# A change to a kernel

A Trainium2 kernel in Tile for eight cores. Each change is traced through the code before it is run; then its result is given, and at the end why.

## The inputs

From the reference program:

~~~python
D_MODEL = 1024
BATCH = 1
SEQ = 256
DEPTH = 2
HEAD_DIM = 64
N_HEADS = D_MODEL // HEAD_DIM
N_HEADS_MOBA = N_HEADS // 2
N_HEADS_DIL = N_HEADS - N_HEADS_MOBA
D_MOBA = N_HEADS_MOBA * HEAD_DIM
D_DIL = N_HEADS_DIL * HEAD_DIM
D_FF = 4 * D_MODEL
MOBA_BLOCK = 256
MOBA_TOPK = 3
MOBA_Q_BLOCK = 32
DILATED_CONFIGS = ((128, 1), (512, 4), (2048, 16))
DIL_Q_BLOCK = 64
ROPE_THETA = 10000.0
NORM_EPS = 1e-6
NEG_INF = -1e30
kernel_name = "hymba_moba_dilated_hybrid"
_drawn_inputs = setup_float32
def setup_float32(seed: int = 0) -> dict:
    key = jax.random.key(0)
    ks = jax.random.split(key, 10)
    f32 = jnp.float32
    return {
        "x": jax.random.normal(ks[0], (BATCH, SEQ, D_MODEL), f32),
        "attn_norm": 1.0 + 0.02 * jax.random.normal(ks[1], (DEPTH, D_MODEL), f32),
        "w_in": jax.random.normal(ks[2], (DEPTH, D_MODEL, 3 * D_MODEL), f32) * D_MODEL ** -0.5,
        "moba_out_norm": 1.0 + 0.02 * jax.random.normal(ks[3], (DEPTH, D_MOBA), f32),
        "dil_out_norm": 1.0 + 0.02 * jax.random.normal(ks[4], (DEPTH, D_DIL), f32),
        "w_out": jax.random.normal(ks[5], (DEPTH, D_MODEL, D_MODEL), f32) * (2 * D_MODEL) ** -0.5,
        "mlp_norm": 1.0 + 0.02 * jax.random.normal(ks[6], (DEPTH, D_MODEL), f32),
        "w_up": jax.random.normal(ks[7], (DEPTH, D_MODEL, D_FF), f32) * D_MODEL ** -0.5,
        "w_down": jax.random.normal(ks[8], (DEPTH, D_FF, D_MODEL), f32) * D_FF ** -0.5,
        "final_norm": 1.0 + 0.02 * jax.random.normal(ks[9], (D_MODEL,), f32),
    }
def setup_float32(seed=0):
    import zlib
    import numpy as np
    out = dict(_drawn_inputs(seed))
    spreads = {}
    factors = {}
    for name, (base, spread) in spreads.items():
        noise = np.random.default_rng([zlib.crc32(name.encode()), seed]).standard_normal(out[name].shape)
        drawn = base * np.exp(spread * noise) if base else spread * noise
        out[name] = __import__('jax').numpy.asarray(drawn.astype(out[name].dtype))
    for name, factor in factors.items():
        out[name] = (out[name] * factor).astype(out[name].dtype)
    return out
def setup_inputs():
    return {k: jnp.asarray(v).astype(jnp.bfloat16) for k, v in setup_float32(0).items()}
~~~

## The kernel

This version passes the check below. Parts that the changes do not touch are left out, as marked.

~~~python
import random
import numpy as np
import ml_dtypes
import concourse.bass as bass
from concourse import mybir
AF = mybir.ActivationFunctionType
ALU = mybir.AluOpType
BF = mybir.dt.bfloat16
F32 = mybir.dt.float32
AX = mybir.AxisListType
C8 = ("core_a", "core_b", "hbm")
C4 = ("core_b", "hbm")
SEQ, D, HD, DEPTH = 256, 1024, 64, 2
EPS = 1e-6
NEG = -1e30
PECOL = 0.0005
FILL = 0.7
def input_shard_spec():
    return {
        "w_in": (None, None, "core_a"),
        "mlp_norm": (None, C8),
        "moba_out_norm": (None, C4),
        "dil_out_norm": (None, C4),
        "final_norm": (C8,),
        "w_out": (None, None, C8),
        "w_up": (None, None, C8),
        "w_down": (None, C8, None),
    }
def _tables():
    ident = np.eye(128, dtype=np.float32)
# ... lines 31 to 33 left out
    rope = np.stack([cos, cos, sin, -sin], axis=1).reshape(2, 128, 4, 32).transpose(1, 0, 2, 3)
    d = (np.arange(128)[:, None] + 128) - np.arange(256)[None, :]
    moba = np.where(d >= 0, 0.0, NEG)
    mult = (d <= 128).astype(np.int64) + (d % 4 == 0) + (d % 16 == 0)
    mult = np.where(d >= 0, mult, 0)
# ... lines 39 to 49 left out
class Sched:
    def __init__(self):
        self.window = 0.06
        self.tag = "start"
        self.offset = {}
        self.ops = []
        self.nvb = 0
        self.bank_of = {}
    def bank(self):
        self.nvb += 1
        return self.nvb - 1
    def add(self, alts, fn, deps=(), banks=(), kind="op"):
        o = Op()
        o.alts = [alts] if isinstance(alts, tuple) else list(alts)
        o.fn, o.banks, o.kind = fn, tuple(banks), kind
        o.stream = self.tag
        o.deps = [d for d in deps if d is not None]
        o.idx = len(self.ops)
        o.succ = []
        o.est = 0.0
        for d in o.deps:
            d.succ.append(o)
        self.ops.append(o)
        return o
    @staticmethod
    def lat(a, b_eng):
        if a.kind == "load":
            return 0.45
        if a.kind == "xfer":
            return 0.35
        if a.kind == "trig":
            return 0.45
        if a.eng == b_eng:
            return 0.0 if a.eng == "PE" else 0.08
        return 0.24 if a.eng == "PE" else 0.15
    def run(self, nbanks=7):
        ops = self.ops
        for o in ops:
            o.eng = o.alts[0][0]
        for o in reversed(ops):
            m = 0.0
# ... lines 91 to 96 left out
        for o in ops:
            for b in o.banks:
                users.setdefault(b, set()).add(o.idx)
        left = {b: set(u) for b, u in users.items()}
        free_at = [0.0] * nbanks
        owner = [None] * nbanks
        bank_of = {}
        eng_free = {}
        ndep = {o.idx: len(o.deps) for o in ops}
        ready = [o for o in ops if not o.deps]
        order = []
        while ready:
# ... lines 109 to 111 left out
            for o in ready:
                need = [b for b in o.banks if b not in bank_of]
                if len(need) > len(freebanks):
                    continue
                tb = freebanks[len(need) - 1][0] if need else 0.0
                for eng, dur in o.alts:
                    t = max(eng_free.get(eng, 0.0), tb, o.est)
                    for d in o.deps:
                        t = max(t, d.end + self.lat(d, eng))
                    cand.append((t, dur, eng, o))
            if not cand:
                raise RuntimeError("bank deadlock")
            t0, _, e0, _ = min(cand, key=lambda c: (c[0], -c[3].rank))
            best = min(
                (c for c in cand if c[2] == e0 and c[0] <= t0 + self.window),
                key=lambda c: -c[3].rank,
            )
            t, dur, eng, o = best
            if len(o.alts) > 1:
                t, dur, eng, o = min((c for c in cand if c[3] is o), key=lambda c: c[0] + c[1])
            o.start, o.end, o.eng = t, t + dur, eng
            for b in o.banks:
                if b not in bank_of:
                    i = min((free_at[i], i) for i in range(nbanks) if owner[i] is None)[1]
                    owner[i] = b
                    bank_of[b] = i
                left[b].discard(o.idx)
                if not left[b]:
                    i = bank_of[b]
                    owner[i] = None
                    free_at[i] = o.end + 0.15
# ... lines 143 to 150 left out
        self.bank_of = bank_of
        self.order = sorted(order, key=lambda o: (o.start, o.idx))
        return max(o.end for o in ops)
def kernel(tc, ins, outs):
# ... lines 155 to 158 left out
    cb_d = nc.inline_tensor(cb_np, name="const_bf")
    rope_d = nc.inline_tensor(rope_np.reshape(128, 256), name="const_rope")
    mask_d = nc.inline_tensor(mask_np.reshape(256, 256), name="const_mask")
    sel_d = nc.inline_tensor(sel_np.reshape(14, 5).astype(ml_dtypes.bfloat16), name="const_sel")
    sc = Sched()
    with tc.sbuf_pool(name="sb", bufs=1) as sb, tc.psum_pool(name="ps", bufs=1) as ps:
        def st(shape, dt, name):
            return sb.tile(shape, dt, name=name)
        bank_tiles = [ps.tile([128, 512], F32, name=f"bank{i}") for i in range(8)]
        def B(vb, n=512, off=0, parts=slice(0, 128)):
            return bank_tiles[sc.bank_of[vb]][parts, off:off + n]
        cb = st([128, 129], BF, "cb")
        ident = cb[:, 0:128]
# ... lines 172 to 175 left out
        xf = [st([128, 1024], BF, f"xf{h}") for h in range(2)]
        xr = [st([128, 128], BF, f"xr{h}") for h in range(2)]
        w_in = [st([128, 8, 3, 128], BF, f"w_in{l}") for l in range(DEPTH)]
        w_out = [st([128, 8, 128], BF, f"w_out{l}") for l in range(DEPTH)]
        w_up = [st([128, 8, 512], BF, f"w_up{l}") for l in range(DEPTH)]
        w_dn = [st([128, 4, 1024], BF, f"w_dn{l}") for l in range(DEPTH)]
        rope_s = st([128, 2, 4, 32], F32, "rope_s")
        mask = st([128, 256], F32, "mask")
        idf = st([128, 128], F32, "idf")
        gfin = st([128, 128], BF, "gfin")
        eps = st([128, 1], F32, "eps")
        g0 = st([128, 8], F32, "g0")
        g = st([128, 5], F32, "g")
        tab = [st([128, 4, 4, 32], F32, f"tab{h}") for h in range(2)]
        nc.scalar.preload_act_table_set("natural_log_exp_and_others")
        pid = nc.sync.partition_id()
        nc.scalar.dma_start(out=xf[0][:], in_=ins["x"][0, 0:128, :])
        nc.scalar.dma_start(out=g0r[:], in_=ins["attn_norm"][0, :].rearrange("(r c) -> r c", r=8))
        nc.scalar.dma_start(out=cb[:], in_=cb_d[:])
        nc.scalar.dma_start(out=rope_s[:], in_=rope_d[:, :].rearrange("p (a b c) -> p a b c", a=2, b=4))
        nc.vector.memset(eps[:], EPS)
        warm = st([128, 256], BF, "warm")
        nc.vector.memset(warm[:], 0.0)
        def filler(n):
            nc.tensor.matmul(bank_tiles[7][:, 0:n], lhsT=warm[:, 0:128], rhs=warm[:, 0:n], start=True, stop=True)
        RX, SX = {}, {}
        for l in range(DEPTH):
# ... lines 203 to 212 left out
        kT = [st([64, 2, 256], BF, f"kT{l}") for l in range(DEPTH)]
        V = [[st([128, 2, 2, 32], BF, f"V{l}{h}") for h in range(2)] for l in range(DEPTH)]
        def mm(n, fn, deps, banks, f32=False):
            return sc.add(("PE", n * PECOL * (4 if f32 else 1) + 0.003), fn, deps, banks)
        def copy_like(out_, in_, n, deps, banks, scale=None, psum=True, only=None):
            ptr = scale is not None
            ta = 0.06 + 0.00083 * n + (0.093 if ptr else 0)
            tv = 0.065 + (0.00104 * n if psum else 0.0006 * n) + (0.06 if ptr else 0)
            alts = [("ACT", ta), ("DVE", tv)]
            if only:
                alts = [a for a in alts if a[0] == only]
            def fn(eng):
                if eng == "ACT":
                    return nc.scalar.activation(out_(), in_(), AF.Copy, scale=scale if ptr else 1.0)
                if ptr:
                    return nc.vector.tensor_scalar(out=out_(), in0=in_(), scalar1=scale, scalar2=None, op0=ALU.mult)
                return nc.vector.tensor_copy(out=out_(), in_=in_())
            return sc.add(alts, fn, deps, banks)
        def load(dur, fn, deps=()):
            return sc.add(("DMA", dur), fn, deps, kind="load")
        def bcast(dst, src, deps, dur, mode):
            s = sems.pop()
            def fn(eng):
                kw = {"repeat": "R p f -> S p R f"} if mode == "g" else {"rearrange": "R p S f -> S p R f"}
                inc = cc.remote_dma_broadcast_einops(dst[:], src[:], remote_sem=s, **kw)
                cc.wait_inc(s, inc, acquire=[dst[:]])
            trig = sc.add(("POOL", 0.08), fn, deps, kind="trig")
            return sc.add(("DMA", dur), None, [trig], kind="xfer")
        def rstd(parts_view, n, cols, name, deps):
            tot = st([128, cols], F32, name + "t")
            lnv = st([128, cols], F32, name + "l")
            r = st([128, cols], F32, name + "r")
            a = sc.add(("DVE", 0.09), lambda e: nc.vector.reduce_sum(out=tot[:], in_=parts_view(), axis=AX.X), deps)
            b = sc.add(("ACT", 0.2), lambda e: nc.scalar.activation(lnv[:], tot[:], AF.Ln, bias=eps[:], scale=1.0 / n), [a])
            c = sc.add(("ACT", 0.11), lambda e: nc.scalar.activation(r[:], lnv[:], AF.Exp, scale=-0.5), [b])
            return r, c
        def dyn_in(l, s0, s1, k0, k1):
            def fn(e):
                for s in range(s0, s1):
                    i = nc.sync.dma_start(
                        out=w_in[l][:, k0:k1, s, :],
                        in_=ins["w_in"][l, 128 * k0:128 * k1, bass.ds((pid % 4) * 128 + 512 * s, 128)].rearrange("(k p) c -> p k c", p=128))
                return i
            return fn
        L = {}
        L["x0"] = load(0.73, None)
        L["g0"] = load(0.05, None)
        L["cb"] = load(0.18, None)
        L["rope"] = load(0.38, None)
        L["win", 0] = [None] * 12
        L["win", 0][0] = L["win", 0][1] = load(2.92, dyn_in(0, 0, 2, 0, 8))
        L["x1"] = load(0.73, lambda e: nc.sync.dma_start(out=xf[1][:], in_=ins["x"][0, 128:256, :]))
        L["mask"] = load(0.38, lambda e: nc.sync.dma_start(out=mask[:], in_=mask_d[bass.ds((pid // 4) * 128, 128), :]))
        L["win", 0][2] = load(1.46, dyn_in(0, 2, 3, 0, 8))
        def load_rows(e):
            nc.sync.dma_start(out=gr[0:1, :], in_=ins["attn_norm"][1:2, bass.ds(pid * 128, 128)])
            nc.sync.dma_start(out=sel[:], in_=sel_d[bass.ds((pid // 4) * 7, 7), :])
            nc.sync.dma_start(out=gr[1:3, :], in_=ins["mlp_norm"][:, :])
            nc.sync.dma_start(out=gr[3:5, :], in_=ins["moba_out_norm"][:, :])
            return nc.sync.dma_start(out=gr[5:7, :], in_=ins["dil_out_norm"][:, :])
        L["rows"] = load(0.1, load_rows)
        L["xr"] = [
# ... lines 275 to 277 left out
        def load_layer(l):
            if l:
                wl = [load(0.73, dyn_in(l, s, s + 1, 4 * c, 4 * c + 4)) for s in range(3) for c in range(2)]
                L["win", l] = [wl[2 * s + c] for c in range(2) for s in range(3)]
            L["wout", l] = [
                load(0.73, lambda e, c=c: nc.sync.dma_start(
                    out=w_out[l][:, 4 * c:4 * c + 4, :],
                    in_=ins["w_out"][l, 512 * c:512 * c + 512, :].rearrange("(k p) c -> p k c", p=128)))
                for c in range(2)
            ]
            L["wup", l] = [
                load(0.73, lambda e, c=c: nc.sync.dma_start(
                    out=w_up[l][:, 2 * c:2 * c + 2, :],
                    in_=ins["w_up"][l, 256 * c:256 * c + 256, :].rearrange("(k p) c -> p k c", p=128)))
                for c in range(4)
            ]
            L["wdn", l] = [
                load(0.73, lambda e, c=c: nc.sync.dma_start(
                    out=w_dn[l][:, c, :], in_=ins["w_down"][l, 128 * c:128 * c + 128, :]))
                for c in range(4)
            ]
        load_layer(0)
        load_layer(1)
        L["gfin"] = load(0.1, lambda e: nc.sync.dma_start(
            out=gfin[:], in_=ins["final_norm"][:].rearrange("(o c) -> o c", o=1).broadcast_to([128, 128])))
        xstate = {}
        def build():
            vb = sc.bank()
            gmm0 = mm(8, lambda e: nc.tensor.matmul(B(vb, 8), lhsT=g0r[:], rhs=cb[0:8, 0:8], start=True, stop=True), [L["g0"], L["cb"]], [vb])
            gev0 = copy_like(lambda: g0[:], lambda: B(vb, 8), 8, [gmm0], [vb], only="DVE")
            vg = sc.bank()
            gmm = mm(5, lambda e: nc.tensor.matmul(B(vg, 5), lhsT=gr[:], rhs=sel[:], start=True, stop=True), [L["rows"]], [vg])
            gev = copy_like(lambda: g[:], lambda: B(vg, 5), 5, [gmm], [vg], only="DVE")
            idv = sc.add(("POOL", 0.25), lambda e: nc.gpsimd.tensor_copy(out=idf[:], in_=ident), [L["cb"]])
            tabs = [
                sc.add(("POOL", 0.65), lambda e, h=h: nc.gpsimd.tensor_copy(
                    out=tab[h][:], in_=rope_s[:, h].rearrange("p (a o) f -> p a o f", o=1).broadcast_to([128, 4, 4, 32])), [L["rope"]])
                for h in range(2)
            ]
            def gcol(which, l):
                i = {"attn": -1, "mlp": 1, "out": 3}[which] + l
                return g[:, i:i + 1]
            def stage_x(h):
                sc.tag = ("x", -1, h)
                xdep = [L["cb"], L["x0"] if h == 0 else L["x1"]]
                ready = []
                for c in range(2):
# ... lines 325 to 331 left out
                        o = sc.add(("DVE", 0.62), lambda e, vb=vb, c=c: nc.vector.tensor_tensor(
                            out=X0[h][:, 4 * c:4 * c + 4, :], in0=B(vb).rearrange("p (r q) -> p r q", r=4),
                            in1=g0[:, 4 * c:4 * c + 4].rearrange("p (r o) -> p r o", o=1).broadcast_to([128, 4, 128]), op=ALU.mult), ms + [gev0], [vb])
# ... lines 335 to 346 left out
                b = sc.add(("ACT", 0.2), lambda e: nc.scalar.activation(lnv[:], ss[:], AF.Ln, bias=eps[:], scale=1.0 / D), [a])
                c = sc.add(("ACT", 0.11), lambda e: nc.scalar.activation(rs[:], lnv[:], AF.Exp, scale=-0.5), [b])
                return ready, rs, c
            def stage_qkv(l, h, X, xdeps, rs, rsd):
                sc.tag = ("qkv", l, h)
                vb, vv = sc.bank(), sc.bank()
                def wdeps(r, secs):
                    return [L["win", l][3 * (r // 4) + s if l else s] for s in secs]
                prev = None
                for r in range(8):
                    prev = mm(256, lambda e, r=r: nc.tensor.matmul(
                        B(vb, 256).rearrange("p (j s f) -> p j s f", j=2, s=4), lhsT=X[:, r, 0:128],
                        rhs=w_in[l][:, r, 0:2].rearrange("p s (b j f) -> p j (s b) f", b=2, j=2),
# ... lines 360 to 365 left out
                t12 = st([128, 2, 2, 128], BF, f"t12{l}{h}")
                t = sc.add(("DVE", 0.68), lambda e: nc.vector.scalar_tensor_tensor(
                    out=t12[:].rearrange("p t j f -> p t (j f)"),
                    in0=B(vb, 256).rearrange("p (o f) -> p o f", o=1).broadcast_to([128, 2, 256]),
                    scalar=rs[:, 0:1], in1=tab[h][:].rearrange("p (t j) s f -> p t (j s f)", t=2), op0=ALU.mult, op1=ALU.mult),
                    [prev, rsd, tabs[h]], [vb])
                v = copy_like(lambda: V[l][h][:].rearrange("p b j f -> p (b j f)"), lambda: B(vv, 128), 128, [pv, rsd], [vv], scale=rs[:, 0:1], only="ACT")
                vt = sc.bank()
                ms = None
                for j in range(2):
                    for k in range(2):
                        ms = mm(128, lambda e, j=j, k=k: nc.tensor.matmul(
                            B(vt, 128, 128 * j), lhsT=t12[:, k, j if k == 0 else 1 - j, :], rhs=ident, start=k == 0, stop=k == 1), [t, ms], [vt])
                qT = st([64, 2, 128], BF, f"qT{l}{h}")
                q = sc.add(("ACT", 0.27), lambda e: nc.scalar.activation(
                    qT[:], B(vt, 256, 0, slice(0, 64)).rearrange("p (j q) -> p j q", j=2), AF.Copy), [ms], [vt])
                k = sc.add(("DVE", 0.33), lambda e: nc.vector.tensor_copy(
                    out=kT[l][:, :, 128 * h:128 * h + 128], in_=B(vt, 256, 0, slice(64, 128)).rearrange("p (j q) -> p j q", j=2)), [ms], [vt])
                return qT, q, k, v
            def stage_attn(l, h, qT, qd, kds, vds):
                sc.tag = ("attn", l, h)
                nk = 128 * (h + 1)
                nb = h + 1
                vo, vr = sc.bank(), sc.bank()
                pvs, rvs = None, None
                for b in range(2):
                    vs = sc.bank()
                    m = None
                    for j in range(2):
                        m = mm(nk, lambda e, j=j, b=b, vs=vs: nc.tensor.matmul(
                            B(vs, nk), lhsT=qT[32 * b:32 * b + 32, j, :], rhs=kT[l][32 * b:32 * b + 32, j, 0:nk], start=j == 0, stop=j == 1),
                            [qd, m] + kds, [vs])
                    Z = st([128, nk], F32, f"Z{l}{h}{b}")
                    nm = st([128, 1], F32, f"nm{l}{h}{b}")
                    z = sc.add(("DVE", 0.08 + nk * 0.00104), lambda e, vs=vs, Z=Z, nm=nm: nc.vector.tensor_tensor_reduce(
                        out=Z[:], in0=B(vs, nk), in1=mask[:, 256 - nk:256], scale=-0.125, scalar=1e30,
                        op0=ALU.add, op1=ALU.min, accum_out=nm[:]), [m, L["mask"]], [vs])
                    P = st([128, nk], BF, f"P{l}{h}{b}")
                    sm = st([128, 1], F32, f"sm{l}{h}{b}")
                    p = sc.add(("ACT", 0.24 + nk * 0.00083), lambda e, P=P, Z=Z, nm=nm, sm=sm: nc.scalar.activation(
                        P[:], Z[:], AF.Exp, bias=nm[:], scale=-1.0, accum_out=sm[:]), [z])
                    rc = st([128, 1], F32, f"rc{l}{h}{b}")
                    c = sc.add(("DVE", 0.075), lambda e, rc=rc, sm=sm: nc.vector.reciprocal(out=rc[:], in_=sm[:]), [p])
                    dg = st([128, 128], BF, f"dg{l}{h}{b}")
                    dd = sc.add(("DVE", 0.165), lambda e, dg=dg, rc=rc: nc.vector.tensor_scalar(
                        out=dg[:], in0=ident, scalar1=rc[:, 0:1], scalar2=None, op0=ALU.mult), [c])
                    vp = sc.bank()
                    m = None
                    for kb in range(nb):
                        m = mm(128, lambda e, kb=kb, P=P, dg=dg, vp=vp: nc.tensor.matmul(
                            B(vp, 128, 128 * kb), lhsT=P[:, 128 * kb:128 * kb + 128], rhs=dg[:], start=True, stop=True), [dd, p, m], [vp])
                    PT = st([128, nk], BF, f"PT{l}{h}{b}")
                    t = copy_like(lambda PT=PT: PT[:], lambda vp=vp: B(vp, nk), nk, [m], [vp])
                    for kb in range(nb):
                        pvs = mm(128, lambda e, b=b, kb=kb, PT=PT: nc.tensor.matmul(
                            B(vo, 128, 0, slice(64 * b, 64 * b + 64)), lhsT=V[l][kb][:, b].rearrange("p j f -> p (j f)"),
                            rhs=PT[:, 128 * kb:128 * kb + 128], start=kb == 0, stop=kb == nb - 1), [t, pvs, vds[kb]], [vo])
                        rvs = mm(64, lambda e, b=b, kb=kb, PT=PT: nc.tensor.matmul(
                            B(vr, 64, 64 * b), lhsT=PT[:, 128 * kb:128 * kb + 128],
                            rhs=V[l][kb][:, b].rearrange("p j f -> p (j f)"), start=kb == 0, stop=kb == nb - 1), [t, rvs, vds[kb]], [vr])
                ao = st([128, 65], F32, f"ao{l}{h}")
                jk = st([128, 128], BF, f"jk{l}{h}")
                a = sc.add(("DVE", 0.26), lambda e: nc.vector.tensor_scalar(
                    out=ao[:, 0:64].bitcast(BF), in0=B(vo, 128), scalar1=gcol("out", l), scalar2=None, op0=ALU.mult), [pvs, gev], [vo])
                s = sc.add(("ACT", 0.26), lambda e: nc.scalar.activation(
                    jk[:], B(vr, 128), AF.Square, accum_out=ao[:, 64:65]), [rvs], [vr])
                return bcast(RX["E1", l, h], ao, [a, s], 0.76, "g")
            def resid_in(l, h, vx, deps):
                if (h,) not in xstate:
                    return mm(128, lambda e: nc.tensor.matmul(B(vx, 128), lhsT=xr[h][:], rhs=ident, start=True, stop=False), [L["xr"][h], L["cb"]] + deps, [vx])
                xt, xd = xstate[(h,)]
                return mm(128, lambda e: nc.tensor.matmul(B(vx, 128), lhsT=idf[:], rhs=xt[:], start=True, stop=False), [xd, idv] + deps, [vx], f32=True)
            def resid_out(l, h, e, vx, last, gnext):
                pay = st([128, 128], BF, f"pay{e}{l}{h}")
                p = copy_like(lambda: pay[:], lambda: B(vx, 128), 128, [last, gev], [vx], scale=gnext, only="DVE")
                x = bcast(RX[e, l, h], pay, [p], 0.73, "g")
                sq = st([128, 128], BF, f"sq{e}{l}{h}")
                s = sc.add(("ACT", 0.17), lambda e_: nc.scalar.activation(sq[:], B(vx, 128), AF.Square), [last], [vx])
                vq = sc.bank()
                m = mm(2, lambda e_: nc.tensor.matmul(B(vq, 1), lhsT=sq[:], rhs=ones, start=True, stop=True), [s], [vq])
                ss = st([128, 1], F32, f"ss{e}{l}{h}")
                c = copy_like(lambda: ss[:], lambda: B(vq, 1), 1, [m], [vq])
                sx = bcast(SX[e, l, h], ss, [c], 0.02, "g")
                new = st([128, 128], F32, f"xT{e}{l}{h}")
                n = copy_like(lambda: new[:], lambda: B(vx, 128), 128, [last], [vx])
                xstate[(h,)] = (new, n)
                return x, sx
            def stage_wout(l, h, xd):
                sc.tag = ("wout", l, h)
                G = RX["E1", l, h]
                banks = [sc.bank(), sc.bank()]
                ends = []
                for b in range(2):
                    m = None
                    for i in range(4):
                        r = 4 * b + i
                        m = mm(128, lambda e, r=r, i=i, b=b: nc.tensor.matmul(
                            B(banks[b], 128), lhsT=G[:, r, 0:64].bitcast(BF), rhs=w_out[l][:, r, :], start=i == 0, stop=i == 3), [xd, m, L["wout", l][b]], [banks[b]])
                    ends.append(m)
                s, sd = rstd(lambda: G[:, :, 64:65].rearrange("p (b r) c -> p b (r c)", b=2), 512, 2, f"ra{l}{h}", [xd])
                As = st([128, 128], BF, f"As{l}{h}")
                Ds = st([128, 128], BF, f"Ds{l}{h}")
                a = copy_like(lambda: As[:], lambda: B(banks[0], 128), 128, [ends[0], sd], [banks[0]], scale=s[:, 0:1], only="ACT")
                d = copy_like(lambda: Ds[:], lambda: B(banks[1], 128), 128, [ends[1], sd], [banks[1]], scale=s[:, 1:2], only="DVE")
                vx = sc.bank()
                m = resid_in(l, h, vx, [xd])
                m = mm(128, lambda e: nc.tensor.matmul(B(vx, 128), lhsT=As[:], rhs=ident, start=False, stop=False), [a, m], [vx])
                m = mm(128, lambda e: nc.tensor.matmul(B(vx, 128), lhsT=Ds[:], rhs=ident, start=False, stop=True), [d, m], [vx])
                return resid_out(l, h, "E2", vx, m, gcol("mlp", l))
            def stage_mlp(l, h, xd, sxd):
                sc.tag = ("mlp", l, h)
                X = RX["E2", l, h]
                act = st([128, 4, 128], BF, f"act{l}{h}")
                acts = []
                for c in range(2):
                    vu = sc.bank()
                    m = None
                    for i in range(2):
                        f = 2 * c + i
                        for r in range(8):
                            m = mm(128, lambda e, r=r, i=i, f=f, vu=vu: nc.tensor.matmul(
                                B(vu, 128, 128 * i), lhsT=w_up[l][:, r, 128 * f:128 * f + 128], rhs=X[:, r, :], start=r == 0, stop=r == 7),
                                [xd, m, L["wup", l][r // 2]], [vu])
                    rl = st([128, 256], BF, f"rl{l}{h}{c}")
                    a = sc.add(("ACT", 0.265), lambda e, rl=rl, vu=vu: nc.scalar.activation(rl[:], B(vu, 256), AF.Relu), [m], [vu])
                    acts.append(sc.add(("DVE", 0.2), lambda e, rl=rl, c=c: nc.vector.tensor_tensor(
                        out=act[:, 2 * c:2 * c + 2, :].rearrange("p a b -> p (a b)"), in0=rl[:], in1=rl[:], op=ALU.mult), [a]))
                tot = st([128, 1], F32, f"mt{l}{h}")
                ms = st([128, 1], F32, f"mm{l}{h}")
                r2 = st([128, 1], F32, f"r2{l}{h}")
                a = sc.add(("DVE", 0.09), lambda e: nc.vector.reduce_sum(out=tot[:], in_=SX["E2", l, h][:].rearrange("p r b -> p b r"), axis=AX.X), [sxd])
                a = sc.add(("DVE", 0.07), lambda e: nc.vector.tensor_scalar(out=ms[:], in0=tot[:], scalar1=1.0 / D, scalar2=EPS, op0=ALU.mult, op1=ALU.add), [a])
                rd = sc.add(("DVE", 0.075), lambda e: nc.vector.reciprocal(out=r2[:], in_=ms[:]), [a])
                y = st([128, 8, 128], BF, f"y{l}{h}")
                vd = [sc.bank(), sc.bank()]
                last = [None, None]
                for f, c in ((0, 0), (1, 0), (0, 1), (1, 1), (2, 0), (3, 0), (2, 1), (3, 1)):
                    last[c] = mm(512, lambda e, f=f, c=c: nc.tensor.matmul(
                        B(vd[c]), lhsT=act[:, f, :], rhs=w_dn[l][:, f, 512 * c:512 * c + 512], start=f == 0, stop=f == 3),
                        [acts[f // 2], last[c], L["wdn", l][f]], [vd[c]])
                ys = []
                yv = y[:].rearrange("p a b -> p (a b)")
                ys.append(copy_like(lambda: yv[:, 0:512], lambda: B(vd[0]), 512, [last[0], rd], [vd[0]], scale=r2[:, 0:1], only="ACT"))
                ys.append(copy_like(lambda: yv[:, 512:768], lambda: B(vd[1], 256), 256, [last[1], rd], [vd[1]], scale=r2[:, 0:1], only="ACT"))
                ys.append(copy_like(lambda: yv[:, 768:1024], lambda: B(vd[1], 256, 256), 256, [last[1], rd], [vd[1]], scale=r2[:, 0:1], only="DVE"))
                return bcast(RX["E3", l, h], y, ys, 0.73, "a")
            def stage_sum(l, h, yd):
                sc.tag = ("sum", l, h)
                Y = RX["E3", l, h]
                vx = sc.bank()
                if l + 1 < DEPTH:
                    m = resid_in(l, h, vx, [])
                    for r in range(8):
                        m = mm(128, lambda e, r=r: nc.tensor.matmul(B(vx, 128), lhsT=Y[:, r, :], rhs=ident, start=False, stop=r == 7), [m, yd], [vx])
                    return resid_out(l, h, "E4", vx, m, gcol("attn", l + 1))
                xt, xd = xstate[(h,)]
                m = mm(128, lambda e: nc.tensor.matmul(B(vx, 128), lhsT=xt[:], rhs=idf[:], start=True, stop=False), [xd, idv], [vx], f32=True)
                for r in range(8):
                    m = mm(128, lambda e, r=r: nc.tensor.matmul(B(vx, 128), lhsT=ident, rhs=Y[:, r, :], start=False, stop=r == 7), [m, yd], [vx])
                pay = st([128, 65], F32, f"payf{h}")
                junk = st([128, 128], BF, f"junkf{h}")
                a = sc.add(("DVE", 0.27), lambda e: nc.vector.tensor_tensor(out=pay[:, 0:64].bitcast(BF), in0=B(vx, 128), in1=gfin[:], op=ALU.mult), [m, L["gfin"]], [vx])
                s = sc.add(("ACT", 0.26), lambda e: nc.scalar.activation(junk[:], B(vx, 128), AF.Square, accum_out=pay[:, 64:65]), [m], [vx])
                return bcast(RX["E4", l, h], pay, [a, s], 0.76, "g"), None
            def stage_out(h, xd):
                sc.tag = ("out", -1, h)
                R = RX["E4", DEPTH - 1, h]
                rs, rd = rstd(lambda: R[:, :, 64:65].rearrange("p r c -> p c r"), D, 1, f"rf{h}", [xd])
                o = st([128, 8, 128], BF, f"o{h}")
                for c in range(2):
                    d = copy_like(lambda c=c: o[:, 4 * c:4 * c + 4, :], lambda c=c: R[:, 4 * c:4 * c + 4, 0:64].bitcast(BF), 512, [rd], [], scale=rs[:, 0:1], psum=False,
                                  only="ACT" if c else "DVE")
                    e_ = nc.sync if c == 0 else nc.scalar
                    sc.add(("SP" if c == 0 else "ACT", 0.06), lambda e, c=c, e_=e_: e_.dma_start(
                        out=out[0, 128 * h:128 * h + 128, 512 * c:512 * c + 512],
                        in_=o[:, 4 * c:4 * c + 4, :].rearrange("p r q -> p (r q)")), [d])
            xs = [stage_x(h) for h in range(2)]
            src = [(X0[h], xs[h][0], xs[h][1], xs[h][2]) for h in range(2)]
            for l in range(DEPTH):
# ... lines 545 to 557 left out
                if l + 1 < DEPTH:
                    src = []
                    for h in range(2):
                        x, sx = e4[h]
                        S = SX["E4", l, h]
# ... lines 563 to 591 left out
def search(sc, rounds=300, seed=1):
# ... lines 593 to 597 left out
    sc.offset = {t: (4.0 if t[2] == 0 else 0.0) for t in tags}
    sc.run()
    for _ in range(3):
# ... lines 601 to 604 left out
        sc.offset, sc.window = dict(state[0]), state[1]
# ... lines 606 to 618 left out
    sc.offset, sc.window = state[0], state[1]
# ... lines 620 to 622 left out
def emit(tc, sc, filler):
# ... lines 624 to 644 left out
    with tc.manual_schedule():
        for t, _, _, o in timeline:
# ... lines 647 to 660 left out
            if ok:
                gate = max(ok, key=lambda e: e[:2])[2]
                if gate.ins.name not in used:
                    used.add(gate.ins.name)
                    tc.add_manual_dep(
# ... lines 666 to 670 left out
~~~

## The check

Each version is built for the chip and then run in the instruction-level simulator with its race detector on. The run must end, and the outputs must be finite and agree with the reference within bounds. A version can fail by a data race, a semaphore race, a deadlock, NaN or inf, wrong values, a read of memory that it has not written, or a refusal by the build. The simulator fills memory that was never written with NaN and refuses most reads of bytes that still belong to an earlier tile. Tile gives a tile its slot at its first write; tiles of one tag take their slots in the order in which the code first writes them, while other ready work may be reordered; a deadlock over slots is found when the kernel is built.

## Change 1, to the kernel above

~~~diff
--- before.py
+++ after.py
@@ -55,6 +55,7 @@
         self.ops = []
         self.nvb = 0
         self.bank_of = {}
+        self.fixed = {}
     def bank(self):
         self.nvb += 1
         return self.nvb - 1
@@ -74,15 +75,15 @@
     @staticmethod
     def lat(a, b_eng):
         if a.kind == "load":
-            return 0.45
+            return 0.95
         if a.kind == "xfer":
-            return 0.35
+            return 0.42
         if a.kind == "trig":
-            return 0.45
+            return 0.3
         if a.eng == b_eng:
             return 0.0 if a.eng == "PE" else 0.08
-        return 0.24 if a.eng == "PE" else 0.15
-    def run(self, nbanks=7):
+        return 0.22 if a.eng == "PE" else 0.15
+    def run(self, nbanks=5):
         ops = self.ops
         for o in ops:
             o.eng = o.alts[0][0]
@@ -100,7 +101,8 @@
         left = {b: set(u) for b, u in users.items()}
         free_at = [0.0] * nbanks
         owner = [None] * nbanks
-        bank_of = {}
+        bank_of = dict(self.fixed)
+        last_use = {}
         eng_free = {}
         ndep = {o.idx: len(o.deps) for o in ops}
         ready = [o for o in ops if not o.deps]
@@ -118,9 +120,13 @@
                     t = max(eng_free.get(eng, 0.0), tb, o.est)
                     for d in o.deps:
                         t = max(t, d.end + self.lat(d, eng))
+                    for b in o.banks:
+                        u = last_use.get(b)
+                        if u is not None and u.eng != eng:
+                            t = max(t, u.end + self.lat(u, eng))
                     cand.append((t, dur, eng, o))
             if not cand:
-                raise RuntimeError("bank deadlock")
+                return 1e9
             t0, _, e0, _ = min(cand, key=lambda c: (c[0], -c[3].rank))
             best = min(
                 (c for c in cand if c[2] == e0 and c[0] <= t0 + self.window),
@@ -131,6 +137,11 @@
                 t, dur, eng, o = min((c for c in cand if c[3] is o), key=lambda c: c[0] + c[1])
             o.start, o.end, o.eng = t, t + dur, eng
             for b in o.banks:
+                u = last_use.get(b)
+                if u is None or u.end < o.end:
+                    last_use[b] = o
+                if b in self.fixed:
+                    continue
                 if b not in bank_of:
                     i = min((free_at[i], i) for i in range(nbanks) if owner[i] is None)[1]
                     owner[i] = b
@@ -179,7 +190,7 @@
         w_out = [st([128, 8, 128], BF, f"w_out{l}") for l in range(DEPTH)]
         w_up = [st([128, 8, 512], BF, f"w_up{l}") for l in range(DEPTH)]
         w_dn = [st([128, 4, 1024], BF, f"w_dn{l}") for l in range(DEPTH)]
-        rope_s = st([128, 2, 4, 32], F32, "rope_s")
+        rope_s = [st([128, 4, 32], F32, f"rope_s{h}") for h in range(2)]
         mask = st([128, 256], F32, "mask")
         idf = st([128, 128], F32, "idf")
         gfin = st([128, 128], BF, "gfin")
@@ -189,10 +200,10 @@
         tab = [st([128, 4, 4, 32], F32, f"tab{h}") for h in range(2)]
         nc.scalar.preload_act_table_set("natural_log_exp_and_others")
         pid = nc.sync.partition_id()
+        nc.scalar.dma_start(out=cb[:], in_=cb_d[:])
         nc.scalar.dma_start(out=xf[0][:], in_=ins["x"][0, 0:128, :])
         nc.scalar.dma_start(out=g0r[:], in_=ins["attn_norm"][0, :].rearrange("(r c) -> r c", r=8))
-        nc.scalar.dma_start(out=cb[:], in_=cb_d[:])
-        nc.scalar.dma_start(out=rope_s[:], in_=rope_d[:, :].rearrange("p (a b c) -> p a b c", a=2, b=4))
+        nc.scalar.dma_start(out=rope_s[0][:], in_=rope_d[:, 0:128].rearrange("p (b c) -> p b c", b=4))
         nc.vector.memset(eps[:], EPS)
         warm = st([128, 256], BF, "warm")
         nc.vector.memset(warm[:], 0.0)
@@ -236,7 +247,7 @@
                 kw = {"repeat": "R p f -> S p R f"} if mode == "g" else {"rearrange": "R p S f -> S p R f"}
                 inc = cc.remote_dma_broadcast_einops(dst[:], src[:], remote_sem=s, **kw)
                 cc.wait_inc(s, inc, acquire=[dst[:]])
-            trig = sc.add(("POOL", 0.08), fn, deps, kind="trig")
+            trig = sc.add(("POOL", 0.05), fn, deps, kind="trig")
             return sc.add(("DMA", dur), None, [trig], kind="xfer")
         def rstd(parts_view, n, cols, name, deps):
             tot = st([128, cols], F32, name + "t")
@@ -255,15 +266,16 @@
                 return i
             return fn
         L = {}
+        L["cb"] = load(0.18, None)
         L["x0"] = load(0.73, None)
-        L["g0"] = load(0.05, None)
-        L["cb"] = load(0.18, None)
-        L["rope"] = load(0.38, None)
-        L["win", 0] = [None] * 12
-        L["win", 0][0] = L["win", 0][1] = load(2.92, dyn_in(0, 0, 2, 0, 8))
+        L["g0"] = load(0.03, None)
+        L["rope"] = [load(0.19, None)]
+        w0 = [load(1.46, dyn_in(0, 0, 2, 4 * c, 4 * c + 4)) for c in range(2)]
+        L["rope"].append(load(0.19, lambda e: nc.sync.dma_start(out=rope_s[1][:], in_=rope_d[:, 128:256].rearrange("p (b c) -> p b c", b=4))))
         L["x1"] = load(0.73, lambda e: nc.sync.dma_start(out=xf[1][:], in_=ins["x"][0, 128:256, :]))
         L["mask"] = load(0.38, lambda e: nc.sync.dma_start(out=mask[:], in_=mask_d[bass.ds((pid // 4) * 128, 128), :]))
-        L["win", 0][2] = load(1.46, dyn_in(0, 2, 3, 0, 8))
+        wv = load(1.46, dyn_in(0, 2, 3, 0, 8))
+        L["win", 0] = [w0[0], w0[0], wv, w0[1], w0[1], wv]
         def load_rows(e):
             nc.sync.dma_start(out=gr[0:1, :], in_=ins["attn_norm"][1:2, bass.ds(pid * 128, 128)])
             nc.sync.dma_start(out=sel[:], in_=sel_d[bass.ds((pid // 4) * 7, 7), :])
@@ -300,7 +312,8 @@
         load_layer(1)
         L["gfin"] = load(0.1, lambda e: nc.sync.dma_start(
             out=gfin[:], in_=ins["final_norm"][:].rearrange("(o c) -> o c", o=1).broadcast_to([128, 128])))
-        xstate = {}
+        xacc = [sc.bank() for _ in range(2)]
+        sc.fixed = {xacc[0]: 5, xacc[1]: 6}
         def build():
             vb = sc.bank()
             gmm0 = mm(8, lambda e: nc.tensor.matmul(B(vb, 8), lhsT=g0r[:], rhs=cb[0:8, 0:8], start=True, stop=True), [L["g0"], L["cb"]], [vb])
@@ -311,9 +324,10 @@
             idv = sc.add(("POOL", 0.25), lambda e: nc.gpsimd.tensor_copy(out=idf[:], in_=ident), [L["cb"]])
             tabs = [
                 sc.add(("POOL", 0.65), lambda e, h=h: nc.gpsimd.tensor_copy(
-                    out=tab[h][:], in_=rope_s[:, h].rearrange("p (a o) f -> p a o f", o=1).broadcast_to([128, 4, 4, 32])), [L["rope"]])
+                    out=tab[h][:], in_=rope_s[h][:].rearrange("p (a o) f -> p a o f", o=1).broadcast_to([128, 4, 4, 32])), [L["rope"][h]])
                 for h in range(2)
             ]
+            xlast, xfin, xfd = [None, None], [None, None], [None, None]
             def gcol(which, l):
                 i = {"attn": -1, "mlp": 1, "out": 3}[which] + l
                 return g[:, i:i + 1]
@@ -351,7 +365,7 @@
                 sc.tag = ("qkv", l, h)
                 vb, vv = sc.bank(), sc.bank()
                 def wdeps(r, secs):
-                    return [L["win", l][3 * (r // 4) + s if l else s] for s in secs]
+                    return [L["win", l][3 * (r // 4) + s] for s in secs]
                 prev = None
                 for r in range(8):
                     prev = mm(256, lambda e, r=r: nc.tensor.matmul(
@@ -370,17 +384,17 @@
                     scalar=rs[:, 0:1], in1=tab[h][:].rearrange("p (t j) s f -> p t (j s f)", t=2), op0=ALU.mult, op1=ALU.mult),
                     [prev, rsd, tabs[h]], [vb])
                 v = copy_like(lambda: V[l][h][:].rearrange("p b j f -> p (b j f)"), lambda: B(vv, 128), 128, [pv, rsd], [vv], scale=rs[:, 0:1], only="ACT")
-                vt = sc.bank()
-                ms = None
+                qT = st([64, 2, 128], BF, f"qT{l}{h}")
+                q, k = [], []
                 for j in range(2):
-                    for k in range(2):
-                        ms = mm(128, lambda e, j=j, k=k: nc.tensor.matmul(
-                            B(vt, 128, 128 * j), lhsT=t12[:, k, j if k == 0 else 1 - j, :], rhs=ident, start=k == 0, stop=k == 1), [t, ms], [vt])
-                qT = st([64, 2, 128], BF, f"qT{l}{h}")
-                q = sc.add(("ACT", 0.27), lambda e: nc.scalar.activation(
-                    qT[:], B(vt, 256, 0, slice(0, 64)).rearrange("p (j q) -> p j q", j=2), AF.Copy), [ms], [vt])
-                k = sc.add(("DVE", 0.33), lambda e: nc.vector.tensor_copy(
-                    out=kT[l][:, :, 128 * h:128 * h + 128], in_=B(vt, 256, 0, slice(64, 128)).rearrange("p (j q) -> p j q", j=2)), [ms], [vt])
+                    vt = sc.bank()
+                    ms = None
+                    for i in range(2):
+                        ms = mm(128, lambda e, j=j, i=i, vt=vt: nc.tensor.matmul(
+                            B(vt, 128), lhsT=t12[:, i, j if i == 0 else 1 - j, :], rhs=ident, start=i == 0, stop=i == 1), [t, ms], [vt])
+                    eng = "ACT" if j == 0 else "DVE"
+                    q.append(copy_like(lambda j=j: qT[:, j, :], lambda vt=vt: B(vt, 128, 0, slice(0, 64)), 128, [ms], [vt], only=eng))
+                    k.append(copy_like(lambda j=j: kT[l][:, j, 128 * h:128 * h + 128], lambda vt=vt: B(vt, 128, 0, slice(64, 128)), 128, [ms], [vt], only=eng))
                 return qT, q, k, v
             def stage_attn(l, h, qT, qd, kds, vds):
                 sc.tag = ("attn", l, h)
@@ -394,7 +408,7 @@
                     for j in range(2):
                         m = mm(nk, lambda e, j=j, b=b, vs=vs: nc.tensor.matmul(
                             B(vs, nk), lhsT=qT[32 * b:32 * b + 32, j, :], rhs=kT[l][32 * b:32 * b + 32, j, 0:nk], start=j == 0, stop=j == 1),
-                            [qd, m] + kds, [vs])
+                            [qd[j], m] + [kk[j] for kk in kds], [vs])
                     Z = st([128, nk], F32, f"Z{l}{h}{b}")
                     nm = st([128, 1], F32, f"nm{l}{h}{b}")
                     z = sc.add(("DVE", 0.08 + nk * 0.00104), lambda e, vs=vs, Z=Z, nm=nm: nc.vector.tensor_tensor_reduce(
@@ -402,7 +416,7 @@
                         op0=ALU.add, op1=ALU.min, accum_out=nm[:]), [m, L["mask"]], [vs])
                     P = st([128, nk], BF, f"P{l}{h}{b}")
                     sm = st([128, 1], F32, f"sm{l}{h}{b}")
-                    p = sc.add(("ACT", 0.24 + nk * 0.00083), lambda e, P=P, Z=Z, nm=nm, sm=sm: nc.scalar.activation(
+                    p = sc.add(("ACT", 0.28 + nk * 0.00083), lambda e, P=P, Z=Z, nm=nm, sm=sm: nc.scalar.activation(
                         P[:], Z[:], AF.Exp, bias=nm[:], scale=-1.0, accum_out=sm[:]), [z])
                     rc = st([128, 1], F32, f"rc{l}{h}{b}")
                     c = sc.add(("DVE", 0.075), lambda e, rc=rc, sm=sm: nc.vector.reciprocal(out=rc[:], in_=sm[:]), [p])
@@ -430,11 +444,6 @@
                 s = sc.add(("ACT", 0.26), lambda e: nc.scalar.activation(
                     jk[:], B(vr, 128), AF.Square, accum_out=ao[:, 64:65]), [rvs], [vr])
                 return bcast(RX["E1", l, h], ao, [a, s], 0.76, "g")
-            def resid_in(l, h, vx, deps):
-                if (h,) not in xstate:
-                    return mm(128, lambda e: nc.tensor.matmul(B(vx, 128), lhsT=xr[h][:], rhs=ident, start=True, stop=False), [L["xr"][h], L["cb"]] + deps, [vx])
-                xt, xd = xstate[(h,)]
-                return mm(128, lambda e: nc.tensor.matmul(B(vx, 128), lhsT=idf[:], rhs=xt[:], start=True, stop=False), [xd, idv] + deps, [vx], f32=True)
             def resid_out(l, h, e, vx, last, gnext):
                 pay = st([128, 128], BF, f"pay{e}{l}{h}")
                 p = copy_like(lambda: pay[:], lambda: B(vx, 128), 128, [last, gev], [vx], scale=gnext, only="DVE")
@@ -446,9 +455,10 @@
                 ss = st([128, 1], F32, f"ss{e}{l}{h}")
                 c = copy_like(lambda: ss[:], lambda: B(vq, 1), 1, [m], [vq])
                 sx = bcast(SX[e, l, h], ss, [c], 0.02, "g")
-                new = st([128, 128], F32, f"xT{e}{l}{h}")
-                n = copy_like(lambda: new[:], lambda: B(vx, 128), 128, [last], [vx])
-                xstate[(h,)] = (new, n)
+                if e == "E2" and l == DEPTH - 1:
+                    xfin[h] = st([128, 128], F32, f"xT{h}")
+                    xfd[h] = copy_like(lambda: xfin[h][:], lambda: B(vx, 128), 128, [last], [vx])
+                xlast[h] = last
                 return x, sx
             def stage_wout(l, h, xd):
                 sc.tag = ("wout", l, h)
@@ -467,10 +477,11 @@
                 Ds = st([128, 128], BF, f"Ds{l}{h}")
                 a = copy_like(lambda: As[:], lambda: B(banks[0], 128), 128, [ends[0], sd], [banks[0]], scale=s[:, 0:1], only="ACT")
                 d = copy_like(lambda: Ds[:], lambda: B(banks[1], 128), 128, [ends[1], sd], [banks[1]], scale=s[:, 1:2], only="DVE")
-                vx = sc.bank()
-                m = resid_in(l, h, vx, [xd])
-                m = mm(128, lambda e: nc.tensor.matmul(B(vx, 128), lhsT=As[:], rhs=ident, start=False, stop=False), [a, m], [vx])
-                m = mm(128, lambda e: nc.tensor.matmul(B(vx, 128), lhsT=Ds[:], rhs=ident, start=False, stop=True), [d, m], [vx])
+                vx = xacc[h]
+                if l == 0:
+                    xlast[h] = mm(128, lambda e: nc.tensor.matmul(B(vx, 128), lhsT=xr[h][:], rhs=ident, start=True, stop=True, skip_group_check=True), [L["xr"][h], L["cb"]], [vx])
+                m = mm(128, lambda e: nc.tensor.matmul(B(vx, 128), lhsT=As[:], rhs=ident, start=False, stop=False, skip_group_check=True), [a, xlast[h]], [vx])
+                m = mm(128, lambda e: nc.tensor.matmul(B(vx, 128), lhsT=Ds[:], rhs=ident, start=False, stop=True, skip_group_check=True), [d, m], [vx])
                 return resid_out(l, h, "E2", vx, m, gcol("mlp", l))
             def stage_mlp(l, h, xd, sxd):
                 sc.tag = ("mlp", l, h)
@@ -487,9 +498,17 @@
                                 B(vu, 128, 128 * i), lhsT=w_up[l][:, r, 128 * f:128 * f + 128], rhs=X[:, r, :], start=r == 0, stop=r == 7),
                                 [xd, m, L["wup", l][r // 2]], [vu])
                     rl = st([128, 256], BF, f"rl{l}{h}{c}")
-                    a = sc.add(("ACT", 0.265), lambda e, rl=rl, vu=vu: nc.scalar.activation(rl[:], B(vu, 256), AF.Relu), [m], [vu])
-                    acts.append(sc.add(("DVE", 0.2), lambda e, rl=rl, c=c: nc.vector.tensor_tensor(
-                        out=act[:, 2 * c:2 * c + 2, :].rearrange("p a b -> p (a b)"), in0=rl[:], in1=rl[:], op=ALU.mult), [a]))
+                    def relu(e, rl=rl, vu=vu):
+                        if e == "ACT":
+                            return nc.scalar.activation(rl[:], B(vu, 256), AF.Relu)
+                        return nc.vector.tensor_scalar(out=rl[:], in0=B(vu, 256), scalar1=0.0, scalar2=None, op0=ALU.max)
+                    def square(e, rl=rl, c=c):
+                        ao_ = act[:, 2 * c:2 * c + 2, :].rearrange("p a b -> p (a b)")
+                        if e == "ACT":
+                            return nc.scalar.activation(ao_, rl[:], AF.Square)
+                        return nc.vector.tensor_tensor(out=ao_, in0=rl[:], in1=rl[:], op=ALU.mult)
+                    a = sc.add([("ACT", 0.265), ("DVE", 0.335)], relu, [m], [vu])
+                    acts.append(sc.add([("DVE", 0.2), ("ACT", 0.265)], square, [a]))
                 tot = st([128, 1], F32, f"mt{l}{h}")
                 ms = st([128, 1], F32, f"mm{l}{h}")
                 r2 = st([128, 1], F32, f"r2{l}{h}")
@@ -497,28 +516,30 @@
                 a = sc.add(("DVE", 0.07), lambda e: nc.vector.tensor_scalar(out=ms[:], in0=tot[:], scalar1=1.0 / D, scalar2=EPS, op0=ALU.mult, op1=ALU.add), [a])
                 rd = sc.add(("DVE", 0.075), lambda e: nc.vector.reciprocal(out=r2[:], in_=ms[:]), [a])
                 y = st([128, 8, 128], BF, f"y{l}{h}")
-                vd = [sc.bank(), sc.bank()]
-                last = [None, None]
-                for f, c in ((0, 0), (1, 0), (0, 1), (1, 1), (2, 0), (3, 0), (2, 1), (3, 1)):
-                    last[c] = mm(512, lambda e, f=f, c=c: nc.tensor.matmul(
-                        B(vd[c]), lhsT=act[:, f, :], rhs=w_dn[l][:, f, 512 * c:512 * c + 512], start=f == 0, stop=f == 3),
+                parts = ((0, 512, "ACT"), (512, 256, "DVE"), (768, 256, "ACT"))
+                vd = [sc.bank() for _ in parts]
+                last = [None] * 3
+                for f, c in ((0, 0), (1, 0), (0, 1), (1, 1), (0, 2), (1, 2), (2, 0), (3, 0), (2, 1), (3, 1), (2, 2), (3, 2)):
+                    last[c] = mm(parts[c][1], lambda e, f=f, c=c: nc.tensor.matmul(
+                        B(vd[c], parts[c][1]), lhsT=act[:, f, :], rhs=w_dn[l][:, f, parts[c][0]:parts[c][0] + parts[c][1]], start=f == 0, stop=f == 3),
                         [acts[f // 2], last[c], L["wdn", l][f]], [vd[c]])
-                ys = []
                 yv = y[:].rearrange("p a b -> p (a b)")
-                ys.append(copy_like(lambda: yv[:, 0:512], lambda: B(vd[0]), 512, [last[0], rd], [vd[0]], scale=r2[:, 0:1], only="ACT"))
-                ys.append(copy_like(lambda: yv[:, 512:768], lambda: B(vd[1], 256), 256, [last[1], rd], [vd[1]], scale=r2[:, 0:1], only="ACT"))
-                ys.append(copy_like(lambda: yv[:, 768:1024], lambda: B(vd[1], 256, 256), 256, [last[1], rd], [vd[1]], scale=r2[:, 0:1], only="DVE"))
+                ys = [
+                    copy_like(lambda o=o, n=n: yv[:, o:o + n], lambda c=c, n=n: B(vd[c], n), n, [last[c], rd], [vd[c]], scale=r2[:, 0:1], only=eng)
+                    for c, (o, n, eng) in enumerate(parts)
+                ]
                 return bcast(RX["E3", l, h], y, ys, 0.73, "a")
             def stage_sum(l, h, yd):
                 sc.tag = ("sum", l, h)
                 Y = RX["E3", l, h]
+                if l + 1 < DEPTH:
+                    vx = xacc[h]
+                    m = xlast[h]
+                    for r in range(8):
+                        m = mm(128, lambda e, r=r: nc.tensor.matmul(B(vx, 128), lhsT=Y[:, r, :], rhs=ident, start=False, stop=r == 7, skip_group_check=True), [m, yd], [vx])
+                    return resid_out(l, h, "E4", vx, m, gcol("attn", l + 1))
                 vx = sc.bank()
-                if l + 1 < DEPTH:
-                    m = resid_in(l, h, vx, [])
-                    for r in range(8):
-                        m = mm(128, lambda e, r=r: nc.tensor.matmul(B(vx, 128), lhsT=Y[:, r, :], rhs=ident, start=False, stop=r == 7), [m, yd], [vx])
-                    return resid_out(l, h, "E4", vx, m, gcol("attn", l + 1))
-                xt, xd = xstate[(h,)]
+                xt, xd = xfin[h], xfd[h]
                 m = mm(128, lambda e: nc.tensor.matmul(B(vx, 128), lhsT=xt[:], rhs=idf[:], start=True, stop=False), [xd, idv], [vx], f32=True)
                 for r in range(8):
                     m = mm(128, lambda e, r=r: nc.tensor.matmul(B(vx, 128), lhsT=ident, rhs=Y[:, r, :], start=False, stop=r == 7), [m, yd], [vx])
~~~

### Trace

1. The hunks, in diff order.
- `Sched.__init__` gains `fixed`. `lat` constants change. `run` goes from 7 banks to 5.
- `bank_of` starts from `fixed`, and `last_use` delays an op until the bank's last user on another engine has ended. An empty candidate list returns `1e9`. Fixed banks skip allocation and release.
- `rope_s` becomes two tiles of [128,4,32]. The ACT queue loads `cb` first and half 0 of the rope; half 1 goes through `load`.
- The trigger duration changes. `L["rope"]` becomes a list, and layer 0's `w_in` is split into `w0[0]`, `w0[1]`, `wv`, with `L["win",0]` of 6 entries.
- `xacc` takes two virtual banks, fixed at 5 and 6. `xstate` and `resid_in` go; `xlast`, `xfin`, `xfd` come.
- `wdeps` uses one formula. `stage_qkv` uses a bank per `j`, and `q`, `k` become lists. `stage_attn` waits on `qd[j]` and `kk[j]`.
- `stage_wout` and `stage_sum` accumulate in `xacc[h]`. `stage_mlp` gets engine alternatives and three down-projection banks.

2. Bank arithmetic. Dynamic virtual banks get indices 0 to 4, fixed ones 5 and 6, and `filler` writes `bank_tiles[7]`; eight tiles exist. For a fixed bank, `need` is empty because `bank_of = dict(self.fixed)`. After scheduling, `if b in self.fixed: continue` skips `left` and `owner`, so neither 5 nor 6 enters the free list. `last_use` is updated before that `continue`, so readers and writers of the fixed banks are spaced too. `B` looks up `sc.bank_of` lazily, so the final assignment is used. `sc.fixed` is set before `build()` and before any run. No overlap arises.

3. Can five banks block? Two MLP halves may want three `vd` banks each while a `vu` or `vq` bank is still needed. A run that gets stuck now returns 1e9 instead of raising. `self.order` then keeps an earlier run's list. `search` is partly left out, so how it keeps the best state is not visible; a 1e9 cost is naturally a losing one. The starting offset of 4.0 for half 0 separates the halves: with one half alone the MLP holds three `vd` and one `vu`, four of five. Attention for one half holds `vo`, `vr` and at most a `vs` and a `vp` for each head, where `vs` is freed after `z`. A feasible schedule therefore exists, though whether `search` starts on it is not printed.

4. The rope. `rope_np` has shape (128, 2, 4, 32) and is reshaped to 128 by 256, so columns 0:128 are half 0 and 128:256 are half 1. `rearrange("p (b c) -> p b c", b=4)` gives [128,4,32], the tile's shape. The table copy reads `rope_s[h][:]` as p, a=4, o=1, f=32 and broadcasts o to 4, the shape of `tab[h]`. It waits on `L["rope"][h]`: element 0 stands for the ACT DMA, element 1 for the `nc.sync.dma_start` into `rope_s[1]`. Every byte has a writer.

5. Weights of layer 0. `w0[c]` writes k in 4c..4c+3 for sections 0 and 1; `wv` writes section 2 for k 0..7. `wdeps(0,[0,1])` gives indices 0 and 1, both `w0[0]`. At r=3 it is the same; at r=4 and r=7 indices 3 and 4 are `w0[1]`. Section 2 gives index 2 or 5, both `wv`. Layer 1 keeps six entries in the order c outer, s inner, so the formula matches there as well.

6. Transposes in `stage_qkv`. For j=0: a new `vt`, matmul i=0 with `start=True` on `t12[:, 0, 0]`, then i=1 with `stop=True` on `t12[:, 1, 1]`. For j=1: `t12[:, 0, 1]`, then `t12[:, 1, 0]`. These are the removed terms with `k` renamed `i`, and `vt=vt` is bound per iteration. ACT copies both halves of the j=0 bank and DVE both of j=1, so no two evacuating engines share a bank. ACT now reads partitions 64..127 and writes `kT` partitions 0..63; both starts are quadrant aligned and the count is 64, as DVE did. PSUM is read and SBUF written in bf16, which both engines may do.

7. Who waits for `qT` and `kT`? The score matmul j uses `[qd[j], m] + [kk[j] for kk in kds]`, reading `qT[..., j, :]` and `kT[l][..., j, 0:nk]`. For h=1, nk=256 needs both halves' `k`. The build loop that forms `kds` is left out; the list form passes through if it only collects `k`. Any missing scheduling edge would matter through emission order alone, and none is missing in these lines.

8. The residual accumulator, by hand for h=0. Layer 0: `xr` matmul with `start=True` into bank 5, columns 0..127. The PSUM page of the Trainium skill says this clears the bits of the whole bank over the written quadrants and sets those of the written columns; later matmuls without it add. Next `As` and `Ds` with `start=False` depend on `xlast[h]`, then on each other, so they add. `resid_out` sets `xlast[h]` to the `Ds` matmul. `stage_sum(0)` adds eight `Y` terms, all `start=False`. Layer 1 skips the `xr` matmul and adds `As`, `Ds`. Nothing else starts a group in bank 5, so the bits stay set. The same skill page states that ACT and DVE do not alter them; here they only read.

9. Could a later accumulate overwrite the sum before its readers take it? After E2 the readers are `pay` (DVE) and `sq` (ACT). The `stage_sum` matmul waits on `yd`; `y` waits on `acts`, which wait on `xd`, the broadcast of `pay`. `y` also waits on `rd`, which follows `sxd`, from `ss`, from `sq`. Both reads precede it in the graph. After E4 in layer 0, `pay` and `ss` feed layer 1's QKV, whose outputs lead through attention and E1 to `As` and `Ds`; the wiring of `src` is partly left out, but `x` and `sx` are its printed sources. The extra reader `xfin` copy occurs only at E2 of layer 1, after which bank 5 has no writer: `stage_sum` of the last layer takes `sc.bank()`. Tile also orders same-bank accesses once emission order is right.

10. Values of the new residual. Before, `resid_in` re-injected the fp32 copy through `idf`; now the fp32 sum simply stays. Orientation is unchanged: `xr.T`, `As.T`, `Y[:, r].T`. The last layer reads `xfin[h]`, written by `xfd[h]`, and the matmul lists `xd`. `idv` is still a dependency where `idf` is used. The intermediate reads follow a matmul with `stop=True`, and `skip_group_check=True` appears on every matmul into `xacc`, including the first, so reopening a closed group is declared consistently. The Trainium skill allows a synchronised read of a partial sum mid-group.

11. The MLP. `relu` on DVE is `max` with immediate 0.0 from PSUM to bf16 SBUF; one PSUM input, legal. `square` on ACT uses `AF.Square`, which the kernel already issues. `rl`, `vu`, `c` are bound as defaults. Down-projection: `parts` covers 0..511, 512..767, 768..1023; each bank gets f=0 with start, then 1, 2, 3 with stop. First trip (0,0) writes 512 columns, middle (1,2) 256, last (3,2) stops bank 2. The copies bind `o`, `n`, `c`, write all 1024 columns of `y`, and each waits on `last[c]` and `rd`. `bcast` waits on all three.

12. Broadcast order and space. The number of `bcast` calls and `sems.pop()` is unchanged, and every core runs the same schedule. SBUF shrinks by the removed fp32 `xT` tiles. The remaining doubt is the left-out `search` under five banks.

13. Weighing. The riskiest new access is the `start=False` matmul of `stage_sum` into bank 5 or 6 after the E2 reads; `[m, yd]`, with `yd` downstream of `pay` and `sq`, closes it. No certain or likely fault was found. The forecast is a pass, with the reduced bank count and the group check flag as the residual risks.

Verdict before the run: it passes the check (chance of passing: 82 in 100).

### Result

The version passed the check.

## Why change 1 passed

A near version was refused by the build:

~~~text
AssertionError: scalar_tensor_tensor: in0 and in1 cannot both be in PSUM; an instruction reads at most one non-scalar input from PSUM (copy one to SBUF first)
~~~

From that version to this one (the hunks that bear on the fault; one other is left out):

~~~diff
--- before.py
+++ after.py
@@ -480,7 +480,7 @@
                 vx = xacc[h]
                 if l == 0:
-                    xlast[h] = mm(128, lambda e: nc.tensor.matmul(B(vx, 128), lhsT=xr[h][:], rhs=ident, start=True, stop=True), [L["xr"][h], L["cb"]], [vx])
-                m = mm(128, lambda e: nc.tensor.matmul(B(vx, 128), lhsT=As[:], rhs=ident, start=False, stop=False), [a, xlast[h]], [vx])
-                m = mm(128, lambda e: nc.tensor.matmul(B(vx, 128), lhsT=Ds[:], rhs=ident, start=False, stop=True), [d, m], [vx])
+                    xlast[h] = mm(128, lambda e: nc.tensor.matmul(B(vx, 128), lhsT=xr[h][:], rhs=ident, start=True, stop=True, skip_group_check=True), [L["xr"][h], L["cb"]], [vx])
+                m = mm(128, lambda e: nc.tensor.matmul(B(vx, 128), lhsT=As[:], rhs=ident, start=False, stop=False, skip_group_check=True), [a, xlast[h]], [vx])
+                m = mm(128, lambda e: nc.tensor.matmul(B(vx, 128), lhsT=Ds[:], rhs=ident, start=False, stop=True, skip_group_check=True), [d, m], [vx])
                 return resid_out(l, h, "E2", vx, m, gcol("mlp", l))
             def stage_mlp(l, h, xd, sxd):
@@ -498,7 +498,16 @@
                                 B(vu, 128, 128 * i), lhsT=w_up[l][:, r, 128 * f:128 * f + 128], rhs=X[:, r, :], start=r == 0, stop=r == 7),
                                 [xd, m, L["wup", l][r // 2]], [vu])
-                    acts.append(sc.add(("DVE", 0.4), lambda e, c=c, vu=vu: nc.vector.scalar_tensor_tensor(
-                        out=act[:, 2 * c:2 * c + 2, :].rearrange("p a b -> p (a b)"), in0=B(vu, 256), scalar=0.0, in1=B(vu, 256),
-                        op0=ALU.max, op1=ALU.mult), [m], [vu]))
+                    rl = st([128, 256], BF, f"rl{l}{h}{c}")
+                    def relu(e, rl=rl, vu=vu):
+                        if e == "ACT":
+                            return nc.scalar.activation(rl[:], B(vu, 256), AF.Relu)
+                        return nc.vector.tensor_scalar(out=rl[:], in0=B(vu, 256), scalar1=0.0, scalar2=None, op0=ALU.max)
+                    def square(e, rl=rl, c=c):
+                        ao_ = act[:, 2 * c:2 * c + 2, :].rearrange("p a b -> p (a b)")
+                        if e == "ACT":
+                            return nc.scalar.activation(ao_, rl[:], AF.Square)
+                        return nc.vector.tensor_tensor(out=ao_, in0=rl[:], in1=rl[:], op=ALU.mult)
+                    a = sc.add([("ACT", 0.265), ("DVE", 0.335)], relu, [m], [vu])
+                    acts.append(sc.add([("DVE", 0.2), ("ACT", 0.265)], square, [a]))
                 tot = st([128, 1], F32, f"mt{l}{h}")
                 ms = st([128, 1], F32, f"mm{l}{h}")
@@ -528,5 +537,5 @@
                     m = xlast[h]
                     for r in range(8):
-                        m = mm(128, lambda e, r=r: nc.tensor.matmul(B(vx, 128), lhsT=Y[:, r, :], rhs=ident, start=False, stop=r == 7), [m, yd], [vx])
+                        m = mm(128, lambda e, r=r: nc.tensor.matmul(B(vx, 128), lhsT=Y[:, r, :], rhs=ident, start=False, stop=r == 7, skip_group_check=True), [m, yd], [vx])
                     return resid_out(l, h, "E4", vx, m, gcol("attn", l + 1))
                 vx = sc.bank()
~~~

The place most exposed to the build's rule is the MLP activation, whose two steps this change lets the scheduler place on either ACT or DVE. In the near version one DVE instruction, `scalar_tensor_tensor`, took `in0=B(vu, 256)` and `in1=B(vu, 256)`. Both are the same PSUM bank, and the builder's message refuses it: at most one non-scalar input from PSUM. The PSUM page states the same limit for VectorE and says that a second PSUM input is read as zeros without an error, so the refusal guards a wrong result.

Here `relu` reads `B(vu, 256)` once and writes the SBUF tile `rl`; `square` takes `in0=rl[:], in1=rl[:]`, or `AF.Square` of `rl[:]` on ACT. No printed DVE instruction has two PSUM inputs.

The long-lived accumulators hold for a separate reason: `sc.fixed = {xacc[0]: 5, xacc[1]: 6}` with `nbanks=5` gives them banks of their own, only the layer-0 `xr` matmul has `start=True`, and each later addition depends on `xlast[h]`. The near version also lacked `skip_group_check=True` there; the message says nothing about that, so what its absence would do is not run.

On a chip. No chip run of this version is shown, and a pass in the simulator leaves that open.

The trace in hindsight. The forecast was right. Steps 8 and 9 carried it for the accumulator, step 11 for the activation, where "one PSUM input, legal" is the point on which the near version failed.

Step 3's bound "Attention for one half holds `vo`, `vr` and at most a `vs` and a `vp` for each head" is true but too loose: with two heads it allows six banks, above the five available. A head's `vp` is first taken after `z`, which frees its `vs`, so one half holds at most four. Its claim that the offset "separates the halves" rested on lines left out, and it left open whether `search` starts on a feasible schedule; the pass settles that one was found.

Step 7 rested on the left-out `kds` wiring, step 9 on that of `src`; the pass settles both for the simulator. Step 10's reading of `skip_group_check` was a guess from its name.

To carry over. When a fused DVE instruction is put on a matmul result, count its tensor inputs that lie in PSUM; when a residual stays in PSUM across stages, check that its bank is reserved and that only its first matmul starts a group.
